# A change to a kernel

A Trainium2 kernel in Tile. Each change is traced through the code before it is run; then its result is given, and at the end why.

## The inputs

From the reference program:

~~~python
D_MODEL = 1024
BATCH = 1
SEQ = 256
DEPTH = 2
GRID_W = 64
CTX_LEN = 256
EPS = 1e-6
SSD_INNER = 1024
SSD_HEAD_DIM = 64
SSD_HEADS = SSD_INNER // SSD_HEAD_DIM
SSD_GROUPS = 4
SSD_HPG = SSD_HEADS // SSD_GROUPS
SSD_STATE = 128
SSD_CONV = 5
SSD_CHUNK = 128
SSD_CONV_DIM = SSD_INNER + 2 * SSD_GROUPS * SSD_STATE
ROPE_FREQS = SSD_STATE // 4
ROPE_BASE = 10000.0
NA_HEAD_DIM = 64
NA_WIDTH = 512
NA_HEADS = NA_WIDTH // NA_HEAD_DIM
NA_ROWS = 8
NA_COLS = 16
GM_WIDTH = 512
GM_GROUPS = 8
GM_GROUP_DIM = GM_WIDTH // GM_GROUPS
GM_CHUNK = 128
N_BRANCH = 3
FFN_HIDDEN = ((8 * D_MODEL + 3 * 256 - 1) // (3 * 256)) * 256
IN_SIZES = (SSD_INNER, SSD_CONV_DIM, 2 * SSD_HEADS, 3 * NA_WIDTH, 2 * GM_WIDTH, N_BRANCH * D_MODEL)
IN_WIDTH = sum(IN_SIZES)
kernel_name = 'hybrid_ssd_natten_gmlp_dit_block'
_first_inputs = setup_inputs
_narrow_inputs = setup_inputs
~~~

The reference program's inputs, by name, type and shape:

~~~text
x: float32 [1, 256, 1024]
c: float32 [1, 1024]
ctx: float32 [1, 256, 1024]
c_ctx: float32 [1024]
w_mod: float32 [2, 1024, 6144]
b_mod: float32 [2, 6144]
norm1: float32 [2, 1024]
w_in: float32 [2, 1024, 8736]
b_gate: float32 [2, 3072]
conv_w: float32 [2, 5, 2048]
conv_b: float32 [2, 2048]
a_log: float32 [2, 2, 16]
dt_bias: float32 [2, 2, 16]
d_skip: float32 [2, 16]
ssd_norm: float32 [2, 1024]
q_norm: float32 [2, 64]
k_norm: float32 [2, 64]
rpb: float32 [2, 8, 15, 31]
gm_norm: float32 [2, 512]
w_spatial: float32 [2, 8, 128, 128]
b_spatial: float32 [2, 8, 128]
w_branch_ssd: float32 [2, 1024, 1024]
w_branch_na: float32 [2, 512, 1024]
w_branch_gm: float32 [2, 512, 1024]
w_out: float32 [2, 1024, 1024]
norm2: float32 [2, 1024]
w_ffn_in: float32 [2, 1024, 5632]
w_ffn_out: float32 [2, 2816, 1024]
~~~

## The kernel

This version passes the check below. Parts that the changes do not touch are left out, as marked.

~~~python
from contextlib import ExitStack
import numpy as np
import concourse.bass as bass
import concourse.tile as tile
from concourse import mybir
from concourse._compat import with_exitstack
F32 = mybir.dt.float32
F32R = mybir.dt.float32r
BF16 = mybir.dt.bfloat16
AF = mybir.ActivationFunctionType
ALU = mybir.AluOpType
AX = mybir.AxisListType
MUL, ADD, SUB, MAX, MIN = ALU.mult, ALU.add, ALU.subtract, ALU.max, ALU.min
D = 1024
EPS = 1e-6
NL = 2
TOK = 512
NH = 158
FF = 22
NEG = -1.0e30
P_BMOD, P_N1, P_N2, P_BG, P_CB, P_CW, P_SN, P_GN, P_QN, P_KN, P_DS = (
    0, 48, 56, 64, 88, 104, 184, 192, 196, 197, 198)
NPV = 206
C_GT, C_LE, C_LT, C_GE, C_ONE, C_ID, C_MF, C_MB = (128 * i for i in range(8))
C_COS = 1024
C_SIN = 1280
C_ROW = 1536
C_BS = 1568
C_SP = 1600
NC_ = 1604
N_T = 61
N_W = 5
LA = 2
N_WARM = 34
N_Y = (2, 3)
R_SSD = (1.0, 1.0)
R_ATT = (0.85, 0.8)
R_MOD0 = 0.0
R_MOD = 0.48
R_MODF = 0.7
K_LOW = (4, 4)
DT = 0.5
F_A = 0.5
F_B = 1.0
A_T = (2, 3)
A_P = (4, 5)
KT = 4
R_SEL = 0
M_SEL = 2
L_SEL = 1
N_ST = 5
DT_Y = (5, 5)
L_W = (1, 1)
L_Y = (2, 2)
L_S = (1, 1)
G0 = (3, 3)
G1 = (2, 2)
A_N = (0.5, 0.5)
A_S = (0.5, 0.5)
C_A = (0, 0)
C_B = (1.0, 1.0)
C_C = (2.0, 2.0)
C_D = (0.5, 0.5)
C_E = (0.5, 0.5)
C_F = (0.5, 0.5)
D_0 = (2, 2)
D_1 = (3, 3)
Q_0 = (1, 1)
Q_1 = (0, 0)
Q_2 = (3, 3)
L_G = (4, 4)
Z_S = (1.0, 1.0)
Y_S = (0.5, 0.5)
M_S = (0.5, 0.5)
G_S = (0.5, 0.5)
F_LAG = (3, 3)
@with_exitstack
def kernel_body(ctx: ExitStack, tc: tile.TileContext, a, out):
    nc = tc.nc
    ctx.enter_context(tc.manual_schedule())
    PE, ACT, DVE, SP = nc.tensor, nc.scalar, nc.vector, nc.sync
    cpool = ctx.enter_context(tc.tile_pool(name="const", bufs=1))
    lpool = ctx.enter_context(tc.tile_pool(name="layer", bufs=2))
    tpool = ctx.enter_context(tc.tile_pool(name="t", bufs=N_T))
    rpool = ctx.enter_context(tc.tile_pool(name="raw", bufs=5))
    wpool = ctx.enter_context(tc.tile_pool(name="w", bufs=N_W))
    spool = ctx.enter_context(tc.tile_pool(name="small", bufs=6))
    pspool = ctx.enter_context(tc.tile_pool(name="ps", bufs=8, space=bass.MemoryType.PSUM))
    dpool = ctx.enter_context(tc.tile_pool(name="dram", bufs=1, space=bass.MemoryType.DRAM))
    cnt = [0]
    def nm(s):
        cnt[0] += 1
        return f"{s}{cnt[0]}"
    def T(s="t", dt=F32):
        return tpool.tile([128, TOK], dt, tag="t", name=nm(s))
    def S(s="s"):
        return pspool.tile([128, 512], F32, tag="p", name=nm(s))
    def small(w, tag, bufs=None):
        return spool.tile([128, w], F32, tag=tag, name=nm(tag), bufs=bufs)
    def mm(o, l, r, start=True, stop=True):
        PE.matmul(o, l, r, start=start, stop=stop)
    cst = cpool.tile([128, NC_], F32, name="cst")
    csil = cpool.tile([128, 2, D], F32, name="csil")
    csT = cpool.tile([128, 8, 32], F32, name="csT")
    scr = cpool.tile([128, D], BF16, name="scr")
    pv, rw = {}, {}
    def load_params(l):
        pv[l] = lpool.tile([128, NPV], F32, tag="pv", name=nm("pv"))
        rw[l] = lpool.tile([128, 64], F32, tag="rw", name=nm("rw"), bufs=1)
        SP.dma_start(out=pv[l], in_=a["pv"][l])
        SP.dma_start(out=rw[l], in_=a["rows"][l])
    epsb = cpool.tile([128, 1], F32, name="epsb")
    DVE.memset(epsb, EPS)
    eps4 = cpool.tile([128, 1], F32, name="eps4")
    DVE.memset(eps4, 4.0 * EPS)
    eps64 = cpool.tile([128, 1], F32, name="eps64")
    DVE.memset(eps64, 64.0 * EPS)
    idb = cpool.tile([128, 128], BF16, name="idb")
    mfb = cpool.tile([128, 256], BF16, name="mfb")
    sel = cpool.tile([128, 32], F32R, name="sel")
    selp = cpool.tile([128, 2, 2, 64], F32R, name="selp")
    lom = cpool.tile([128, 1], F32, name="lom")
    ident = cst[:, C_ID:C_ID + 128]
    ones = cst[:, C_ONE:C_ONE + 128]
    def U(c):
        return cst[:, c:c + 128]
    modr, modA1, modA2, modg1 = {}, {}, {}, {}
    def mod_new(l):
        modr[l] = lpool.tile([128, 48, 2], F32, tag="modr", name=nm("modr"))
        DVE.memset(modr[l], 0.0)
        modA1[l] = lpool.tile([128, 8, 2], F32, tag="modA1", name=nm("modA1"))
        modA2[l] = lpool.tile([128, 8, 2], F32, tag="modA2", name=nm("modA2"))
        modg1[l] = lpool.tile([128, 8, 2], F32, tag="modg1", name=nm("modg1"))
    def mod_fin(l, g, both):
        v0 = 0 if both else 1
        sl = modr[l][:, g * 8:(g + 1) * 8, v0:2]
        bm = pv[l][:, P_BMOD + g * 8:P_BMOD + g * 8 + 8].unsqueeze(2).to_broadcast([128, 8, 2 - v0])
        DVE.tensor_tensor(sl, sl, bm, ADD)
        if g in (1, 4):
            nrm = P_N1 if g == 1 else P_N2
            dst = (modA1 if g == 1 else modA2)[l][:, :, v0:2]
            DVE.scalar_tensor_tensor(
                dst, sl, 1.0, pv[l][:, nrm:nrm + 8].unsqueeze(2).to_broadcast([128, 8, 2 - v0]), ADD, MUL)
        if g == 2:
            DVE.tensor_scalar(modg1[l][:, :, v0:2], sl, 0.5, None, MUL)
    def mod_gen(items):
        seq = [(l, g * 8 + i, both) for l, g, both in items for i in range(8)]
        raws = []
        def load(n):
            l, ft, _ = seq[n]
            r = rpool.tile([128, D], F32, tag="raw", name=nm("wm"))
            SP.dma_start(out=r, in_=a["wmod"][l, ft])
            raws.append(r)
        load(0)
        yield
        for n, (l, ft, both) in enumerate(seq):
            for v in (1, 0) if both else (1,):
                DVE.scalar_tensor_tensor(scr, raws[n], 1.0, csil[:, v, :], MUL, MUL,
                                         accum_out=modr[l][:, ft, v:v + 1])
                if v and both:
                    yield
            if n + 1 < len(seq):
                load(n + 1)
            if ft % 8 == 7:
                mod_fin(l, ft // 8, both)
            yield
    class Stream:
        def __init__(self):
            self.raw, self.w = {}, {}
            self.nl = self.nh = self.ns = 0
            self.ahead = 0
        def load_to(self, n):
            while self.nl <= min(n, NL * NH - 1):
                r = rpool.tile([128, 1024], F32, tag="raw", name=nm("wr"))
                SP.dma_start(out=r, in_=a["ws"][self.nl])
                self.raw[self.nl] = r
                self.nl += 1
        def high(self, n):
            while self.nh <= min(n, NL * NH - 1):
                i = self.nh
                self.load_to(i)
                hi = wpool.tile([128, 1024], F32R, tag="hi", name=nm("hi"))
                lo = wpool.tile([128, 1024], F32R, tag="lo", name=nm("lo"))
                ACT.copy(hi, self.raw[i])
                self.w[i] = (hi, lo)
                self.w.pop(i - 12, None)
                self.nh += 1
        def low(self, n):
            while self.ns <= min(n, NL * NH - 1):
                i = self.ns
                self.high(i)
                hi, lo = self.w[i]
                DVE.tensor_tensor(lo, self.raw.pop(i), hi, SUB)
                self.ns += 1
                self.load_to(i + self.ahead)
        def get(self, idx, n=1, la=LA):
            h, k = divmod(idx, 8)
            self.high(h + la)
            self.low(h + la - (k < K_LOW[h // NH] and la > 0))
            hi, lo = self.w[h]
            return hi[:, k * 128:(k + n) * 128], lo[:, k * 128:(k + n) * 128]
    ws = Stream()
    pos = [0]
    def mm3(ps, wh, wl, ah, al, start, stop):
        mm(ps, wh, ah, start, False)
        mm(ps, wh, al, False, False)
        mm(ps, wl, ah, False, stop)
    def gemm(acts, c0, c1=512, la=LA):
        nk = len(acts)
        ps = S("g")
        for k, (ah, al, b) in enumerate(acts):
            wh, wl = ws.get(pos[0] + k, la=la)
            mm3(ps[:, c0:c1], wh, wl, ah[:, c0 - b:c1 - b], al[:, c0 - b:c1 - b], k == 0, k == nk - 1)
            if k % KT == KT - 1 or k == nk - 1:
                tick((k % KT + 1) / 4 * (c1 - c0) / 512)
        pos[0] += nk
        return ps
    def gemm_group(acts, nk, n, ranges, kmajor, pl=None, tk=True):
        pl = [S("g") for _ in range(n)]
        for r, (c0, c1) in enumerate(ranges):
            for k in range(nk):
                ah, al, b = acts(k, r)
                for m in range(n):
                    wh, wl = ws.get(pos[0] + (k * n + m if kmajor else m * nk + k),
                                    la=LA if kmajor else 1)
                    mm3(pl[m][:, c0:c1], wh, wl, ah[:, c0 - b:c1 - b], al[:, c0 - b:c1 - b], k == 0, k == nk - 1)
                if tk:
                    tick(n / 4 * (c1 - c0) / 512)
        pos[0] += nk * n
        return pl
    queues = {"ssd": [], "att": [], "mod": []}
    rate = {"ssd": 1.0, "att": 1.0, "mod": 0.3}
    debt = {"ssd": 0.0, "att": 0.0, "mod": 0.0}
    def step(q, n=1):
        while n > 0 and queues[q]:
            try:
                next(queues[q][0])
                n -= 1
            except StopIteration:
                queues[q].pop(0)
    def drain(q):
        while queues[q]:
            step(q)
    now = [0.0]
    pending = []
    def later(dt, fn):
        if dt:
            pending.append((now[0] + dt, fn))
        else:
            fn()
    def flush():
        while pending:
            pending.sort(key=lambda z: z[0])
            pending.pop(0)[1]()
    def tick(f=1.0):
        now[0] += f
        for z in sorted((z for z in pending if z[0] <= now[0] + 1e-6), key=lambda z: z[0]):
            pending.remove(z)
            z[1]()
        for q in ("ssd", "att", "mod"):
            debt[q] += rate[q] * f
            n = int(debt[q] + 1e-6)
            debt[q] -= n
            step(q, n)
    def split_act(src, c0, s, dt=None):
# ... lines 266 to 268 left out
        else:
            hi, lo = T(s + "h", F32R), T(s + "l", F32R)
        def low():
            DVE.tensor_tensor(lo, src[:, c0:], hi, SUB)
        def high():
            ACT.copy(hi, src[:, c0:])
            later(dt, low)
        later(dt, high)
        return hi, lo, c0
    dummy = cpool.tile([128, 1], F32, name="dummy")
    def table(func):
        ACT.activation(dummy, epsb, func)
    class SumSq:
        def __init__(self):
            self.acc, self.last, self.rs = T("acc"), None, None
        def add(self, src, k, c0, c1, dt=None):
            if k == 0:
                sq = self.acc
            elif k == 7:
                sq = self.last = self.last if self.last is not None else T("sq")
            else:
                sq = T("sq")
            def square():
                ACT.activation(sq[:, c0:c1], src[:, c0:c1], AF.Square)
                later(dt, total)
            def total():
                if 0 < k < 7:
                    DVE.tensor_tensor(self.acc[:, c0:c1], self.acc[:, c0:c1], sq[:, c0:c1], ADD)
            later(dt, square)
        def root(self, c0, c1, scale, bias):
            i0, i1 = c0 // 128, c1 // 128
            ps, self.st = S(), small(4, "rst")
            for i in range(i0, i1):
                sl = slice(i * 128, i * 128 + 128)
                mm(ps[:, i:i + 1], self.acc[:, sl], ones[:, 0:1], True, False)
                mm(ps[:, i:i + 1], self.last[:, sl], ones[:, 0:1], False, True)
            ACT.activation(self.st[:, i0:i1], ps[:, i0:i1], AF.Sqrt, scale=scale, bias=bias)
            DVE.reciprocal(self.st[:, i0:i1], self.st[:, i0:i1])
        def spread(self, c0, c1):
            if self.rs is None:
                self.rs = S("rs")
            for i in range(c0 // 128, c1 // 128):
                mm(self.rs[:, i * 128:i * 128 + 128], self.st[:, i:i + 1].to_broadcast([128, 128]), ident)
            return self.rs
    class MakeH:
        def __init__(self, x, rs, A, l, sh, h, c0, c1, b):
            self.v = x, rs, A, l, sh, h, c0, c1, b
            self.k, self.low = 0, None
        def to(self, k):
            x, rs, A, l, sh, h, c0, c1, b = self.v
            while self.k <= min(k, 7):
                k_ = self.k
                t = T("hx")
                hi, lo = (z[:, c0 - b:c1 - b] for z in h[k_][0:2])
                v = c0 // 256
                s = modr[l][:, sh * 8 + k_, v:v + 1]
                DVE.scalar_tensor_tensor(t[:, c0:c1], x[k_][:, c0:c1], A[l][:, k_, v:v + 1], rs[:, c0:c1], MUL, MUL)
                ACT.activation(hi, t[:, c0:c1], AF.Identity, bias=s)
                if self.low:
                    self.low()
                self.low = lambda lo=lo, t=t, hi=hi, s=s: DVE.scalar_tensor_tensor(lo, t[:, c0:c1], s, hi, ADD, SUB)
                self.k += 1
            if k >= 7 and self.low:
                self.low()
                self.low = None
    ALL, LAT, CTX = (0, 512), (256, 512), (0, 256)
    lat = slice(256, 512)
    class Scaled:
        def __init__(self, x, A, l, sh):
            self.v = x, A, l, sh
            self.y = []
        def add(self, dt=None):
            x, A, l, sh = self.v
            k = len(self.y)
            hi, lo = T("yh", F32R), T("yl", F32R)
            s, c = A[l][:, k, 1:2], modr[l][:, sh * 8 + k, 0:2]
            ACT.copy(hi[:, 256:258], c)
            def high():
                ACT.activation(hi[:, 0:256], x[k][:, lat], AF.Identity, scale=s)
                later(dt, low)
            def low():
                DVE.tensor_tensor(lo[:, 256:258], c, hi[:, 256:258], SUB)
                DVE.scalar_tensor_tensor(lo[:, 0:256], x[k][:, lat], s, hi[:, 0:256], MUL, SUB)
            later(dt, high)
            self.y.append((hi, lo, 0))
        def root(self, rs):
            self.rs = T("rsb")
            ACT.copy(self.rs[:, lat], rs[:, lat])
            return rs
        def norm(self, ps):
            t, c = T("yn"), small(1, "yc")
            DVE.tensor_copy(c, ps[:, 257:258])
            DVE.tensor_tensor(t[:, lat], ps[:, 0:256], self.rs[:, lat], MUL)
            return t, c
    mod_new(0)
    SP.dma_start(out=csT, in_=a["cT"])
    x = []
    for k in range(8):
        t = T("x")
        SP.dma_start(out=t, in_=a["xT"][:, k, :])
        x.append(t)
    for i0, i1 in ((C_ONE, C_MF), (C_ROW, C_BS)):
        SP.dma_start(out=cst[:, i0:i1], in_=a["cst"][:, i0:i1])
    DVE.memset(scr, 0.0)
    ps = S()
    for _ in range(N_WARM):
        mm(ps, scr[:, 0:128], scr[:, 0:512])
    ACT.activation(csT, csT, AF.Silu)
    table(AF.Sqrt)
    sqn = SumSq()
    for k in range(8):
        sqn.add(x[k], k, *ALL)
    wm1 = {}
    def start_load(k):
        wm1[k] = [T("wm") for _ in range(4)]
        for i, t in enumerate(wm1[k]):
            SP.dma_start(out=t, in_=a["wm1"][k, i])
    for k in range(N_ST):
        if k % 2 == 0:
            ws.load_to(k // 2)
        start_load(k)
        if k == 0:
            load_params(0)
    bm1 = cpool.tile([128, 8], F32, name="bm1")
    DVE.tensor_scalar(bm1, pv[0][:, P_BMOD + 8:P_BMOD + 16], 1.0, None, ADD)
    h = [(T("hh", F32R), T("hl", F32R), 0) for _ in range(8)]
    prow = {}
    def start_rows(k):
        ps = S()
        for c in range(8):
            q = c % 4
            mm(ps[32 * q:32 * q + 32, 0:256], csT[:, c, :], wm1[k][c // 2][:, (c % 2) * 256:(c % 2) * 256 + 256],
               c < 4, c >= 4)
        wm1.pop(k)
        prow[k] = T("rows")
        ACT.copy(prow[k][:, 0:256], ps[:, 0:256])
    def start_mod(k):
        ps, rows = S(), prow.pop(k)
        for i in (0, 1):
            mm(ps[:, 2 * i:2 * i + 2], rows[:, i * 128:i * 128 + 128], cst[:, C_ROW:C_ROW + 2])
        sh, A = modr[0][:, k, :], modA1[0][:, k, :]
        DVE.tensor_scalar(A, ps[:, 2:4], bm1[:, k:k + 1], pv[0][:, P_N1 + k:P_N1 + k + 1], ADD, MUL)
        DVE.tensor_scalar(sh, ps[:, 0:2], pv[0][:, P_BMOD + k:P_BMOD + k + 1], None, ADD)
        for v in (0, 1):
            sl = slice(v * 256, (v + 1) * 256)
            DVE.tensor_scalar(x[k][:, sl], x[k][:, sl], A[:, v:v + 1], sh[:, v:v + 1], MUL, ADD)
    def start_high(k):
        ACT.copy(h[k][0], x[k])
    def start_low(k):
        DVE.tensor_tensor(h[k][1], x[k], h[k][0], SUB)
    ws.high(0)
    sqn.root(0, 512, 1.0 / D, epsb)
    ws.low(0)
    rs = sqn.spread(0, 512)
    start_rows(0)
    pl = [S("g") for _ in range(4)]
    DVE.tensor_tensor(x[0], x[0], rs, MUL)
    start_mod(0)
    start_rows(1)
    start_high(0)
    DVE.tensor_tensor(x[1], x[1], rs, MUL)
    start_low(0)
    start_mod(1)
    start_high(1)
    for s in range(2, 10):
        if s + N_ST - 2 < 8:
            start_load(s + N_ST - 2)
            if (s + N_ST) % 2 == 0:
                ws.load_to((s + N_ST - 2) // 2)
        if s + N_ST - 2 >= 8:
            ws.load_to(min(s + N_ST - 6, 7))
        for m in range(4):
            if m == R_SEL and s < 8:
                start_rows(s)
            if m == 1:
                if s < 9:
                    start_low(s - 1)
                if s < 8:
                    DVE.tensor_tensor(x[s], x[s], rs, MUL)
            if m == M_SEL and s < 8:
                start_mod(s)
                start_high(s)
            if m == L_SEL and s % 2 == 1:
                ws.low((s - 1) // 2)
            wh, wl = ws.get((s - 2) * 4 + m, la=0 if s < 7 else 1)
            mm3(pl[m], wh, wl, h[s - 2][0], h[s - 2][1], s == 2, s == 9)
    pos[0] += 32
    ws.ahead = 3
    x = None
    xmid = dpool.tile([128, 8, TOK], F32, name="xmid")
    xend = dpool.tile([128, 8, 256], F32, name="xend")
    hctx = []
    for l in range(NL):
        last = l == NL - 1
        c0 = 256 if last else 0
        t0 = c0 // 128
        P = pv[l]
        def pcol(c, n=1):
            return P[:, c:c + n]
        DVE.tensor_scalar(pcol(P_BG, 120), pcol(P_BG, 120), 0.5, None, MUL)
        if last:
            def acts(k, r):
                if k == 7:
                    flush()
                if k == 2:
                    sqn.root(0, 512, 1.0 / D, epsb)
                elif k == 4:
                    rs = ysc.root(sqn.spread(0, 512))
                    hlat.append(MakeH(x, rs, modA1, 1, 0, h, 256, 512, 0))
                    hctx[:] = [MakeH(x, rs, modA1, 1, 0, h, 0, 256, 0)]
                if k >= 4:
                    if k % 2 == 0:
                        ws.low(pos[0] // 8 + (k + 4) // 2)
                    hlat[0].to((k - 4) * 2 + 1)
                return ysc.y[k]
            hlat = []
            pl = gemm_group(acts, 8, 4, ((0, 258),), True)
        u = []
        for i in range(4):
            if last:
                t, c = ysc.norm(pl[i])
                ACT.activation(t[:, lat], t[:, lat], AF.Gelu_apprx_tanh, bias=c)
            else:
                t = T("u")
                ACT.activation(t, pl[i], AF.Gelu_apprx_tanh)
            u.append(t)
        if not last:
            SP.dma_start(out=cst[:, 0:C_ONE], in_=a["cst"][:, 0:C_ONE])
            SP.dma_start(out=cst[:, C_MF:C_ROW], in_=a["cst"][:, C_MF:C_ROW])
            SP.dma_start(out=cst[:, C_BS:NC_], in_=a["cst"][:, C_BS:NC_])
            DVE.tensor_copy(idb, ident)
            DVE.tensor_copy(mfb, cst[:, C_MF:C_MF + 256])
            DVE.tensor_scalar(sel, cst[:, C_ROW:C_ROW + 32], -1.0, None, MUL)
            DVE.tensor_copy(selp, cst[:, C_SP:C_SP + 4].rearrange("p (a b) -> p a b", a=2).unsqueeze(3).to_broadcast(
                [128, 2, 2, 64]))
            DVE.tensor_reduce(out=lom, in_=cst[:, C_ROW + 4:C_ROW + 8], op=ADD, axis=AX.X)
            DVE.tensor_scalar(lom, lom, -1.0, None, MUL)
        def token_major(n0, evac, between=()):
            p0 = pos[0]
            pos[0] += 16
            between = list(between)
            for tp in range(n0 // 2, 2):
                ps = S("g")
                for i in (0, 1):
                    tt = tp * 2 + i
                    o = ps[:, i * 256:i * 256 + 256]
                    sl = slice(tt * 128, tt * 128 + 128)
                    for k in range(8):
                        wh, wl = ws.get(p0 + 2 * k, 2)
                        ah, al, _ = h[k]
                        mm(o, ah[:, sl], wh, k == 0, False)
                        mm(o, ah[:, sl], wl, False, False)
                        mm(o, al[:, sl], wh, False, k == 7)
                    tick()
                for i in (0, 1):
                    evac(tp * 2 + i, ps[:, i * 256:i * 256 + 256])
                if between:
                    between.pop(0)()
        ygm = []
        def gmlp():
            for _ in range(G0[l]):
                yield
            for j in range(4):
                ps = S()
                for i in range(t0, 4):
                    for q in (0, 1):
                        g = 2 * j + q
                        mm(ps[64 * q:64 * q + 64, i * 128:i * 128 + 128], vg[i][:, g * 64:g * 64 + 64],
                           wst[g // 4][:, (g % 4) * 128:(g % 4) * 128 + 128])
                y = T("gy")
                n = 4 - t0
                DVE.scalar_tensor_tensor(
                    y[:, c0:].rearrange("p (c t) -> p c t", t=128),
                    ps[:, c0:].rearrange("p (c t) -> p c t", t=128), pcol(P_GN + j),
                    bsb[:, j * 128:j * 128 + 128].unsqueeze(1).to_broadcast([128, n, 128]), MUL, ADD)
                DVE.tensor_tensor(y[:, c0:], y[:, c0:], u[j][:, c0:], MUL)
                ygm.append(split_act(y, c0, "yg", G_S[l]))
                for _ in range(G1[l]):
                    yield
        Bt, Ct, xs = [], [], []
        def conv(ps, m, b0):
            acc = T("xbc")
            pv3 = ps[:, b0:].rearrange("p (s t) -> p s t", t=256)
            av3 = acc[:, b0:].rearrange("p (s t) -> p s t", t=256)
            w = lambda j: pcol(P_CW + m * 5 + j)
            ACT.activation(acc[:, b0:], ps[:, b0:], AF.Identity, scale=w(2), bias=pcol(P_CB + m))
            def taps(*js):
                for j in js:
                    d = j - 2
                    o0, o1 = max(0, -d), 256 - max(0, d)
                    DVE.scalar_tensor_tensor(av3[:, :, o0:o1], pv3[:, :, o0 + d:o1 + d], w(j),
                                             av3[:, :, o0:o1], MUL, ADD)
            later(C_A[l], lambda: taps(0, 1))
            later(C_B[l], lambda: taps(3, 4))
            def silu():
                th = T("ct")
                ACT.activation(th[:, b0:], acc[:, b0:], AF.Tanh)
                later(C_D[l], lambda: finish(th))
            def finish(th):
                DVE.scalar_tensor_tensor(acc[:, b0:], th[:, b0:], 1.0, acc[:, b0:], ADD, MUL)
                if m >= 8:
                    later(C_E[l], lambda: rope(acc))
            later(C_C[l], silu)
            return acc
        def rope(t):
            sw = T("sw")
            for q in range(4):
                ACT.copy(sw[32 * q:32 * q + 32, 0:256], t[32 * (q ^ 1):32 * (q ^ 1) + 32, lat])
            DVE.tensor_tensor(t[:, lat], t[:, lat], cst[:, C_COS:C_COS + 256], MUL)
            def turned():
                DVE.tensor_tensor(sw[:, 0:256], sw[:, 0:256], cst[:, C_SIN:C_SIN + 256], MUL)
                DVE.tensor_tensor(t[:, lat], t[:, lat], sw[:, 0:256], ADD)
            later(C_F[l], turned)
        dtr = T("dtr")
        def dt_gemm():
            ps = S("g")
            for k0 in (0, 4):
                for p in (0, 1):
                    for q in range(4):
                        k = k0 + q
                        mm(ps[32 * q:32 * q + 32, :], wdt[:, k * 32:k * 32 + 32], h[k][p].bitcast(F32),
                           k0 + p == 0, k0 + p == 5)
            ACT.copy(dtr, ps)
        def conv_tile(i):
            b = c0 if 4 <= i < 8 else 0
            ps = gemm(h, b)
            (Bt if i < 4 else Ct if i < 8 else xs).append(conv(ps, (8 + i) % 16, b))
        dtt = lpool.tile([128, 4, 32], F32, tag="dtt", name=nm("dtt"), bufs=1)
        nF = lpool.tile([128, 2, 2, 2, 2, 16], F32, tag="nF", name=nm("nF"), bufs=1)
        eS = lpool.tile([128, 2, 2, 16], F32, tag="eS", name=nm("eS"), bufs=1)
        Rt = {}
        def dt_gen():
            for _ in range(D_0[l]):
                yield
            ps = S()
            for i in range(4):
                mm(ps[:, i * 32:(i + 1) * 32], dtr[:, i * 128:(i + 1) * 128], cst[:, C_ROW:C_ROW + 32])
            W = T("dtw")
            raw, e, s, s2 = (W[:, i * 128:i * 128 + 128] for i in range(4))
            W2 = T("dtw")
            p, dn = W2[:, 0:128], W2[:, 128:256]
            A = W2[:, 256:288]
            r3 = raw.rearrange("p (i h) -> p i h", h=32)
            DVE.tensor_tensor(r3, ps[:, 0:128].rearrange("p (i h) -> p i h", h=32),
                              rw[l][:, 0:32].unsqueeze(1).to_broadcast([128, 4, 32]), ADD)
            DVE.scalar_tensor_tensor(e, raw, -1.0, raw, MUL, MIN)
            yield
            yield
            ACT.activation(e, e, AF.Exp)
            ACT.activation(A, rw[l][:, 32:64], AF.Exp)
            DVE.tensor_scalar(dn, e, 2.0, None, ADD)
            DVE.reciprocal(dn, dn)
            DVE.tensor_tensor(s, e, dn, MUL)
            DVE.tensor_tensor(s2, s, s, MUL)
            cs = [2.0 / (2 * k + 1) for k in range(1, 9)]
            DVE.tensor_scalar(p, s2, cs[7], None, MUL)
            for c in cs[6::-1]:
                DVE.scalar_tensor_tensor(p, p, c, s2, ADD, MUL)
            DVE.scalar_tensor_tensor(p, p, 2.0, s, ADD, MUL)
            dflat = dtt.rearrange("p i h -> p (i h)")
            DVE.scalar_tensor_tensor(dflat, raw, 0.0, p, MAX, ADD)
            aa, na = W2[:, 384:512], T("na")
            a3 = aa.rearrange("p (i h) -> p i h", h=32)
            n3 = na[:, 0:128].rearrange("p (i h) -> p i h", h=32)
# ... lines 633 to 678 left out
            R, RA = T("R", F32R), T("RA", F32R)
# ... lines 680 to 693 left out
        def ssd_due():
            clock[0] += 1
            due.sort(key=lambda z: z[0])
            while due and due[0][0] <= clock[0]:
                due.pop(0)[1]()
        def ssd_group(g):
# ... lines 700 to 739 left out
            def states():
                ps = S()
                for st in (0, 1):
                    mm(ps, xt0[st][:, 256:384], xw[st], st == 0, st == 1)
                ACT.copy(state, ps)
            due.append((clock[0] + L_S[l], states))
            def xtok(s_, st, hh):
                if s_ == 0:
                    return xt0[st][:, hh * 64:hh * 64 + 64]
                return xt1[:, st * 256 + hh * 64:st * 256 + hh * 64 + 64]
# ... lines 750 to 765 left out
            def weights(s_, hd, ef, eb):
                W = T("W")
# ... lines 768 to 770 left out
                STT = DVE.scalar_tensor_tensor
# ... lines 772 to 780 left out
            def yout(s_, pr, W, ex):
                ps = S()
                for st in (0, 1):
                    for q in (0, 1):
                        mm(ps[64 * q:64 * q + 64, 0:256], xtok(s_, st, 2 * pr + q),
                           W[q][:, st * 256:st * 256 + 256], st == 0, st == 1)
                xx = xs[2 * g + pr][:, s_ * 256:s_ * 256 + 256]
                DVE.scalar_tensor_tensor(xx, xx, pcol(P_DS + 2 * g + pr), ps[:, 0:256], MUL, ADD)
                if s_:
                    DVE.tensor_tensor(xx, xx, ex[:, 0:256], ADD)
                    DVE.tensor_tensor(xx, xx, ex[:, 256:512], ADD)
            def carried(pr):
                pa, pc = S(), S()
                mm(pa, selp[32 * g:32 * g + 32, pr].rearrange("k a b -> k (a b)"), Rt["A"][32 * g:32 * g + 32, :])
                for d in (0, 1):
                    mm(pc[:, d * 256:d * 256 + 256],
                       state[:, d * 256 + pr * 128:d * 256 + pr * 128 + 128], Ct[g][:, lat])
                ex = T("ex")
                ACT.activation(ex, pa, AF.Exp)
                due.append((clock[0] + 1, lambda: DVE.tensor_tensor(ex, ex, pc, MUL)))
                return ex
# ... lines 802 to 811 left out
        def ssd_end():
            while due:
                yield
                ssd_due()
            queues["att"].append(attention())
# ... lines 817 to 827 left out
        def qk_tile(j, kind):
            b = 0 if kind == "k" else c0
            ps = gemm(h, b)
            t, sq = T(kind), T("sq")
            ACT.copy(t[:, b:], ps[:, b:])
            ACT.activation(sq[:, b:], ps[:, b:], AF.Square)
            qsq[kind, j] = sq
            qk[kind, j] = t
# ... lines 836 to 877 left out
                def rest():
                    ACT.copy(Q[o, c0:], q[p, c0:])
                    DVE.tensor_tensor(K[o], k[p], K[p].bitcast(F32), SUB)
                    DVE.tensor_tensor(lo[p, c0:], q[p, c0:], Q[p, c0:].bitcast(F32), SUB)
# ... lines 882 to 886 left out
            def bias_load(hd):
                for n in (2 * hd, 2 * hd + 1):
                    biases[n] = ring[n % 4]
                    SP.dma_start(out=ring[n % 4][:, 256:512], in_=a["rpb"][l, n // 2, n % 2])
            def product(ps, hd, q0, n):
                Q, lo, K, p = st[hd]
                mm(ps, Q[:, q0:q0 + 128], K[:, 0:n], True, False)
                mm(ps, lo[p, q0:q0 + 128], K[p, 0:n], False, True)
# ... lines 895 to 906 left out
                def rest():
                    DVE.reciprocal(st_[:, 6:8], st_[:, 4:6])
                    for qt in (0, 1):
                        DVE.tensor_scalar(pr[qt], pr[qt], st_[:, 6 + qt:7 + qt], None, MUL)
# ... lines 911 to 924 left out
                def rest():
                    DVE.reciprocal(st_[:, 6:8], st_[:, 4:6])
                    for qt in (0, 1):
                        sl = slice(qt * 256, qt * 256 + 256)
                        DVE.tensor_scalar(p[:, sl], p[:, sl], st_[:, 6 + qt:7 + qt], None, MUL)
# ... lines 930 to 944 left out
            def pv_out(s_, j, pts):
                ps = S()
                nk = 4 if s_ else 2
                for kt in range(nk):
                    for q in (0, 1):
                        hd = 2 * j + q
                        mm(ps[64 * q:64 * q + 64, 0:256], va[kt][:, hd * 64:hd * 64 + 64],
                           pts[q][kt // 2][:, (kt % 2) * 256:(kt % 2) * 256 + 256], kt == 0, kt == nk - 1)
                hi, lo, b = yna[j]
                sl = slice(s_ * 256 - b, s_ * 256 + 256 - b)
                ACT.copy(hi[:, sl], ps[:, 0:256])
                DVE.tensor_tensor(lo[:, sl], ps[:, 0:256], hi[:, sl], SUB)
# ... lines 957 to 987 left out
        def vg_half(half):
            def ev(i, o):
                ACT.activation(vg[i][:, half * 256:half * 256 + 256], o, AF.Gelu_apprx_tanh)
                if half:
                    sq = T("sq")
                    ACT.activation(sq, vg[i], AF.Square, accum_out=gss[:, i:i + 1])
                elif last:
                    hctx[0].to((i - 2) * 4 + 3)
            token_major(t0, ev)
        rate.update(ssd=R_SSD[l], att=1.0, mod=R_MOD0)
# ... lines 998 to 1010 left out
        def v_half(half, between):
            def ev(i, o):
                ACT.copy(va[i][:, half * 256:half * 256 + 256], o)
            token_major(0, ev, between)
# ... lines 1015 to 1031 left out
        def gate_tile(br, m):
            ps = gemm(h, c0)
            th = T("th")
            ACT.activation(th[:, c0:], ps[:, c0:], AF.Tanh, scale=0.5, bias=pcol(P_BG + br * 8 + m))
            return th
        def branch_tile(acts, th, m, first):
            ps = gemm(acts, c0)
            if first:
                mixed.append(T("mix"))
                DVE.scalar_tensor_tensor(mixed[m][:, c0:], th[:, c0:], 1.0, ps[:, c0:], ADD, MUL)
            else:
                DVE.scalar_tensor_tensor(th[:, c0:], th[:, c0:], 1.0, ps[:, c0:], ADD, MUL)
                DVE.tensor_tensor(mixed[m][:, c0:], mixed[m][:, c0:], th[:, c0:], ADD)
        def gated_branch(br, acts, first, lag, ready=None, done=None):
            th = {}
            for m in range(8 + lag):
                if m < 8:
                    th[m] = gate_tile(br, m)
                if m == lag and ready:
                    ready()
                if m >= lag:
                    branch_tile(acts, th.pop(m - lag), m - lag, first)
                    if done:
                        done(m - lag)
# ... lines 1056 to 1066 left out
        def ssd_norm():
            yield
            yield
            sqy.root(c0, 512, 1.0 / D, eps4)
            table(AF.Tanh)
            yield
            rs = sqy.spread(c0, 512)
            yield
            for j in range(8):
                DVE.scalar_tensor_tensor(xs[j][:, c0:], xs[j][:, c0:], pcol(P_SN + j), rs[:, c0:], MUL, MUL)
                yssd.append(split_act(xs[j], c0, "ys", Y_S[l]))
                yield
        def na_ready():
            drain("att")
            flush()
            queues["ssd"].append(ssd_norm())
        rate.update(ssd=1.0)
        gated_branch(1, yna, False, F_LAG[l], ready=na_ready)
        mx = []
        def ssd_ready():
            drain("ssd")
            flush()
        def mix_done(m):
            mx.append(split_act(mixed[m], c0, "mx", M_S[l] if m < 7 else None))
            if m == 6:
                ws.low(pos[0] // 8 + 3)
        gated_branch(0, yssd, False, 1, ready=ssd_ready, done=mix_done)
        h = None
        flush()
        table(AF.Sqrt)
        x2, sq2 = [], SumSq()
        for m in range(8):
            xm = T("xm")
            if not last:
                SP.dma_start(out=xm, in_=a["xT"][:, m, :])
            else:
                SP.dma_start(out=xm[:, lat], in_=xend[:, m, :])
            x2.append(xm)
        def residual(xm, ps, gcol, m, r0, r1, sq, turn=False, dt=None):
            for v in (1, 0) if turn else (0, 1):
                if v * 256 < r0 or v * 256 >= r1:
                    continue
                sl = slice(v * 256, v * 256 + 256)
                DVE.scalar_tensor_tensor(xm[:, sl], ps[:, sl], gcol(m, v), xm[:, sl], MUL, ADD)
            if sq:
                sq.add(xm, m, r0, r1, dt)
        def g1(m, v):
            return modg1[l][:, m, v:v + 1]
        h2 = []
        for k in range(8):
            if last:
                t = T("hp", F32R)
                h2.append((t[:, 0:256], t[:, 256:512], 256))
            else:
                h2.append((T("hh", F32R), T("hl", F32R), 0))
        pl = gemm_group(lambda k, r: mx[k], 8, 3, ((c0, 512),), False)
        for m in range(3):
            residual(x2[m], pl[m], g1, m, c0, 512, sq2)
        ysc = Scaled(x2, modA2, l, 3)
        for m in range(3, 8):
            ps = gemm(mx, c0)
            residual(x2[m], ps, g1, m, c0, 512, sq2, m == 7, dt=DT if m < 7 else None)
            for _ in range(2 if m < 6 else 1):
                ysc.add(DT if m < 7 else None)
        drain("mod")
        def acts2(k, r):
            if k == 1:
                sq2.root(c0, 512, 1.0 / D, epsb)
                table(AF.Silu)
            elif k == 3:
                rs = ysc.root(sq2.spread(c0, 512))
                hctx.append(MakeH(x2, rs, modA2, l, 3, h2, 256, 512, c0))
                if not last:
                    hctx.append(MakeH(x2, rs, modA2, l, 3, h2, 0, 256, 0))
            elif k > 3:
                hctx[-1].to(k - 4)
            if k in (2, 5):
                ws.low(pos[0] // 8 + 2 + k // 4)
            if k == 7:
                flush()
            return ysc.y[k]
        def swiglu(pa, pb, r0, r1, scaled, st):
            s, t = st
            if scaled:
                (ta, ca), (tb, cb) = (ysc.norm(p) for p in (pa, pb))
                ACT.activation(s[:, r0:r1], ta[:, r0:r1], AF.Silu, bias=ca)
                later(F_A, lambda: DVE.scalar_tensor_tensor(t[:, r0:r1], tb[:, r0:r1], cb, s[:, r0:r1], ADD, MUL))
            else:
                ACT.activation(s[:, r0:r1], pa[:, r0:r1], AF.Silu)
                DVE.tensor_tensor(t[:, r0:r1], s[:, r0:r1], pb[:, r0:r1], MUL)
            if r0 == c0:
                f.append(split_act(t, c0, "f", F_B if scaled else None))
        f = []
        hctx.clear()
        sts = []
        p0 = pos[0]
        for j in range(N_Y[l]):
            sts.append((T("s"), T("f")))
            if j == 0:
                pl = gemm_group(acts2, 8, 2, ((0, 258),), False)
            else:
                pl = []
                for i in (0, 1):
                    pl.append(gemm(ysc.y, 0, 258, LA if last else 1 - i))
                    hctx[-1].to(4 * j + 2 * i - 1)
            swiglu(*pl, 256, 512, True, sts[j])
        hctx[-1].to(7)
        ysc = None
        if not last:
            pos[0] = p0
            for j in range(N_Y[l]):
                pl = []
                for i in (0, 1):
                    pl.append(gemm(h2, 0, 256))
                    hctx[0].to(4 * j + 2 * i + 1)
                swiglu(*pl, 0, 256, False, sts[j])
            for i in range(8):
                SP.dma_start(out=xmid[:, i, :], in_=x2[i])
            load_params(l + 1)
            mod_new(l + 1)
            queues["mod"].append(mod_gen([(l, 5, True), (l + 1, 0, True), (l + 1, 1, True)]
                                         + [(l + 1, g, False) for g in (2, 3, 4, 5)]))
            rate.update(mod=R_MODF)
        for j in range(len(f), FF):
            pa = gemm(h2, c0)
            pb = gemm(h2, c0)
            swiglu(pa, pb, c0, 512, False, (T("s"), T("f")))
        h2 = None
        table(AF.Sqrt)
        def g2(m, v):
            return modr[l][:, 40 + m, v:v + 1]
        if not last:
            sqn = SumSq()
            xn = []
            def xload(m):
                xm = T("xr")
                SP.dma_start(out=xm, in_=xmid[:, m, :])
                xn.append(xm)
            xload(0)
            for m in range(8):
                if m == 7:
                    drain("mod")
                    ysc = Scaled(xn, modA1, l + 1, 0)
                    ps = S("g")
                    for k in range(FF):
                        wh, wl = ws.get(pos[0] + k)
                        mm3(ps, wh, wl, f[k][0], f[k][1], k == 0, k == FF - 1)
                        tick(0.25)
                        if k % 2 and 3 <= k < 17:
                            ysc.add(0.5)
                    pos[0] += FF
                else:
                    ps = gemm(f, 0)
                    xload(m + 1)
                residual(xn[m], ps, g2, m, 0, 512, sqn, m == 7)
                SP.dma_start(out=xend[:, m, :], in_=xn[m][:, lat])
            x = xn
            h = [(T("hh", F32R), T("hl", F32R), 0) for _ in range(8)]
            ysc.add()
        else:
            for m in range(8):
                ps = gemm(f, 256)
                o = T("o")
                DVE.scalar_tensor_tensor(o[:, lat], ps[:, lat], g2(m, 1), x2[m][:, lat], MUL, ADD)
                SP.dma_start(out=out[:, m, :], in_=o[:, lat])
def _constants():
    i = np.arange(128)
    t, s = i[:, None], i[None, :]
    c = np.zeros((128, NC_), np.float32)
    c[:, C_GT:C_GT + 128] = t > s
    c[:, C_LE:C_LE + 128] = t <= s
    c[:, C_LT:C_LT + 128] = t < s
    c[:, C_GE:C_GE + 128] = t >= s
    c[:, C_ONE:C_ONE + 128] = 1.0
    c[:, C_ID:C_ID + 128] = t == s
    c[:, C_MF:C_MF + 128] = np.where(t <= s, 0.0, NEG)
    c[:, C_MB:C_MB + 128] = np.where(t >= s, 0.0, NEG)
    for v in range(8):
        c[:, C_BS + v] = i // 64 == v % 2
    for v in range(4):
        c[:, C_SP + v] = (i % 32 < 8) & (i % 4 == v)
    tok = np.arange(256)
    fr = np.power(np.float32(10000.0), -np.arange(32, dtype=np.float32) / np.float32(32)).astype(np.float32)
    ang = np.where((i < 64)[:, None], (tok // 64)[None, :], (tok % 64)[None, :]).astype(np.float32) * fr[i % 32][:, None]
    c[:, C_COS:C_COS + 256] = np.cos(ang)
    c[:, C_SIN:C_SIN + 256] = np.sin(ang) * np.where((i // 32) % 2 == 0, -1.0, 1.0)[:, None]
    for v in range(32):
        c[:, C_ROW + v] = i % 32 == v
    return c
def _tiles(w):
    k, m = w.shape
    return w.reshape(k // 128, 128, m // 128, 128).transpose(2, 1, 0, 3)
def _layout(inp):
    f = {k: np.asarray(v) for k, v in inp.items()}
    A = {}
    xc = np.concatenate([f["ctx"][0], f["x"][0]], 0)
    A["xT"] = np.ascontiguousarray(xc.T.reshape(8, 128, TOK).transpose(1, 0, 2))
    A["cvec"] = np.ascontiguousarray(np.broadcast_to(np.stack([f["c_ctx"], f["c"][0]])[None], (128, 2, D)))
    A["cst"] = _constants()
    ct = np.zeros((128, 8, 32), np.float32)
    ct[:, :, 0] = f["c_ctx"].reshape(8, 128).T
    ct[:, :, 1] = f["c"][0].reshape(8, 128).T
    A["cT"] = ct
    w1 = f["w_mod"][0][:, 0:2 * D].reshape(4, 2, 128, 2, 8, 128)
    A["wm1"] = np.ascontiguousarray(w1.transpose(4, 0, 2, 1, 3, 5)).reshape(8, 4, 128, 512)
    A["wmod"] = np.ascontiguousarray(f["w_mod"].transpose(0, 2, 1)).reshape(NL, 48, 128, D)
    col = lambda v: v.reshape(-1, 128).T
    pvs, rows, wss, wdts, wst, bsb, rpb = [], [], [], [], [], [], []
    dup = np.arange(128) % 64
    tok = np.arange(256)
    r, c = tok // 64, tok % 64
    cs = np.clip(c - 8, 0, 48)
    ok = (c[None, :] >= cs[:, None]) & (c[None, :] < cs[:, None] + 16)
    ri = r[None, :] - r[:, None] + 7
    ci = np.clip(c[None, :] - c[:, None] + 15, 0, 30)
    for l in range(NL):
        p = np.zeros((128, NPV), np.float32)
        p[:, P_BMOD:P_BMOD + 48] = col(f["b_mod"][l])
        p[:, P_N1:P_N1 + 8] = col(f["norm1"][l])
        p[:, P_N2:P_N2 + 8] = col(f["norm2"][l])
        p[:, P_BG:P_BG + 24] = col(f["b_gate"][l])
        p[:, P_CB:P_CB + 16] = col(f["conv_b"][l])
        p[:, P_CW:P_CW + 80] = f["conv_w"][l].reshape(5, 16, 128).transpose(2, 1, 0).reshape(128, 80)
        p[:, P_SN:P_SN + 8] = col(f["ssd_norm"][l])
        p[:, P_GN:P_GN + 4] = col(f["gm_norm"][l])
        p[:, P_QN] = f["q_norm"][l][dup]
        p[:, P_KN] = f["k_norm"][l][dup]
        p[:, P_DS:P_DS + 8] = col(np.repeat(f["d_skip"][l], 64))
        pvs.append(p)
        rr = np.concatenate([f["dt_bias"][l].reshape(-1), f["a_log"][l].reshape(-1)])
        rows.append(np.broadcast_to(rr[None], (128, 64)))
        w = f["w_in"][l]
        z, xbc, dt, qkv, uv, gt = np.split(w, np.cumsum([1024, 2048, 32, 1536, 1024])[:5], axis=1)
        wdts.append(dt.reshape(8, 128, 32).transpose(1, 0, 2).reshape(128, 256))
        seq = []
        def feat(m):
            seq.append(_tiles(m).transpose(1, 0, 2, 3).reshape(128, -1, 1024).transpose(1, 0, 2))
        def toks(m):
            for j in range(m.shape[1] // 256):
                b = m[:, j * 256:(j + 1) * 256].reshape(2, 4, 128, 256).transpose(0, 2, 1, 3)
                seq.append(b.reshape(2, 128, 1024))
        def gated(g, wb, lag):
            gt_, bt_ = _tiles(g), _tiles(wb)
            parts = []
            for m in range(8 + lag):
                if m < 8:
                    parts.append(gt_[m].reshape(128, -1))
                if m >= lag:
                    parts.append(bt_[m - lag].reshape(128, -1))
            seq.append(np.concatenate(parts, 1).reshape(128, -1, 1024).transpose(1, 0, 2))
        ut = _tiles(uv[:, 0:512])
        seq.append(ut.transpose(1, 2, 0, 3).reshape(128, 4, 1024).transpose(1, 0, 2))
        toks(uv[:, 512:])
        for g in range(4):
            for j, i in enumerate((8 + g, 12 + g, 2 * g, 2 * g + 1)):
                feat(xbc[:, i * 128:i * 128 + 128])
                if g < 2:
                    i = (512, 0)[g] + j * 128
                    feat(qkv[:, i:i + 128])
                elif j == 0:
                    toks(qkv[:, 512 + g * 256:768 + g * 256])
        gated(gt[:, 2048:], f["w_branch_gm"][l], 1)
        feat(z)
        gated(gt[:, 1024:2048], f["w_branch_na"][l], F_LAG[l])
        gated(gt[:, 0:1024], f["w_branch_ssd"][l], 1)
        feat(f["w_out"][l])
        fi = _tiles(f["w_ffn_in"][l]).reshape(2, FF, 128, 1024).transpose(1, 0, 2, 3).reshape(2 * FF, 128, 1024)
        seq.append(fi)
        feat(f["w_ffn_out"][l])
        wss.append(np.concatenate(seq, 0))
        assert wss[-1].shape == (NH, 128, 1024)
        wst.append(f["w_spatial"][l].transpose(2, 0, 1).reshape(128, 1024))
        bb = np.repeat(f["b_spatial"][l], 64, axis=0).reshape(4, 128, 128)
        bsb.append(bb.transpose(1, 0, 2).reshape(128, 512))
        b = f["rpb"][l][:, ri, ci]
        b = np.where(ok[None], b, np.float32(NEG)).astype(np.float32)
        rpb.append(b.reshape(8, 2, 128, 256))
    for k, v in dict(pv=pvs, rows=rows, wdt=wdts, wsT=wst, bsb=bsb, rpb=rpb).items():
        A[k] = np.ascontiguousarray(np.stack(v))
    A["ws"] = np.ascontiguousarray(np.concatenate(wss, 0))
    return A
def _build(nc, arrays):
    aps = {k: nc.dram_tensor(f"in_{k}", v.shape, mybir.dt.from_np(v.dtype), kind="ExternalInput").ap()
           for k, v in arrays.items()}
    out = nc.dram_tensor("out_0", (128, 8, 256), F32, kind="ExternalOutput").ap()
    with tile.TileContext(nc) as tc:
        kernel_body(tc, aps, out)
def kernel(**inputs):
    import concourse.bacc as bacc
    from concourse.bass_utils import run_bass_kernel_spmd
    arrays = _layout(inputs)
    nc = bacc.Bacc("TRN2", target_bir_lowering=False, num_devices=1)
    _build(nc, arrays)
    r = run_bass_kernel_spmd(nc, [{f"in_{k}": v for k, v in arrays.items()}], core_ids=[0])
    o = r.results[0]["out_0"]
    return np.ascontiguousarray(o.transpose(2, 1, 0).reshape(1, 256, D))
~~~

## The check

Each version is built for the chip and then run in the instruction-level simulator with its race detector on. The run must end, and the outputs must be finite and agree with the reference within bounds. A version can fail by a data race, a semaphore race, a deadlock, NaN or inf, wrong values, a read of memory that it has not written, or a refusal by the build. The simulator fills memory that was never written with NaN and refuses most reads of bytes that still belong to an earlier tile. Tile gives a tile its slot at its first write; tiles of one tag take their slots in the order in which the code first writes them, while other ready work may be reordered; a deadlock over slots is found when the kernel is built. The race detector takes semaphore waits and drains, with what follows from them, as order. Queue order serves between TensorE's matmuls and transposes, except in the row-tile case below; on another engine it does not order a compute instruction's write after an earlier compute instruction's read, whatever the distance. It also counts as data races, when nothing orders them, two engines on one PSUM bank and 32-partition quadrant, reads included; two matmuls from different row tiles of one tiling mode into one bank and quadrant; and two Pool instructions in which different Q7 cores both read or both write the same 16 partitions, the cores being counted from each operand's start partition. A wait on an engine's compute instruction covers its earlier compute instructions. Most reads of SBUF or PSUM bytes last written under another tensor's name are refused, padding included.

## Change 1, to the kernel above

~~~diff
--- before.py
+++ after.py
@@ -48,6 +48,11 @@
 R_SEL = 0
 M_SEL = 2
 L_SEL = 1
+U_A = 17
+U_B = 21
+U_C = 2
+U_D = 3
+U_S = 4
 N_ST = 5
 DT_Y = (5, 5)
 L_W = (1, 1)
@@ -472,14 +477,14 @@
                     flush()
                 if k == 2:
                     sqn.root(0, 512, 1.0 / D, epsb)
-                elif k == 4:
+                elif k == U_S:
                     rs = ysc.root(sqn.spread(0, 512))
                     hlat.append(MakeH(x, rs, modA1, 1, 0, h, 256, 512, 0))
                     hctx[:] = [MakeH(x, rs, modA1, 1, 0, h, 0, 256, 0)]
-                if k >= 4:
-                    if k % 2 == 0:
-                        ws.low(pos[0] // 8 + (k + 4) // 2)
-                    hlat[0].to((k - 4) * 2 + 1)
+                if k in (U_C, U_D):
+                    ws.low(pos[0] // 8 + (4 if k == U_C else 5))
+                if k >= U_S:
+                    hlat[0].to((k - U_S) * 8 // (8 - U_S))
                 return ysc.y[k]
             hlat = []
             pl = gemm_group(acts, 8, 4, ((0, 258),), True)
@@ -1214,6 +1219,8 @@
                         tick(0.25)
                         if k % 2 and 3 <= k < 17:
                             ysc.add(0.5)
+                        if k in (U_A, U_B):
+                            ws.low((pos[0] + FF) // 8 + (2 if k == U_A else 3))
                     pos[0] += FF
                 else:
                     ps = gemm(f, 0)
~~~

### Trace

1. The diff, hunk by hunk.
 - Constants: U_A=17, U_B=21, U_C=2, U_D=3, U_S=4 are added; no memory.
 - `acts` in the `if last:` branch: the spread/MakeH block is keyed on `k == U_S`. `ws.low` moves from k=4,6 to k=2,3. The argument of `hlat[0].to` becomes `(k - U_S) * 8 // (8 - U_S)`. Touched: tags "hi", "lo" (5 slots each), "raw" (5 slots), and the eight h pairs plus the "hx" temporaries in tag "t".
 - End of layer 0, m == 7: `ws.low` is called at k=17 and k=21. Touched: tags "hi", "lo", "raw".

2. The stream position at m == 7. NH=158, so layer 1 starts at index 1264 and `pos[0]` is 1264-22 = 1242 there. At k=17 the index is 1259, h=157, remainder 3. `get` gives high(159), and since 3 < K_LOW[0]=4, low(158). The new call is `ws.low(1264 // 8 + 2)` = low(160). At k=21 the index is 1263, h=157, remainder 7, and the new call is low(161). These are layer 1's third and fourth weight tiles.

3. Can the early hi/lo tiles overwrite weights still in use, or wait on a later matmul? Tile 160 takes the slot of 155. Tile 155 covers indices 1240 to 1247, so its last reader is k=5 of m == 7, issued before k=17. Tile 161 takes the slot of 156, indices 1248 to 1255, last reader k=13, before k=21. Tile 157, still being read, keeps its slot. Neither a stale read nor a wait on a later matmul arises.

4. Raw slots over the same calls. low(158) has run `self.load_to(i + self.ahead)` with ahead=3, so 161 is loaded. In low(160), i=159: subtract, then load 162 into the slot of 157, whose copy and subtraction are both issued. Then i=160: high, subtract, load 163 into the slot of 158, also finished. At k=21, load 164 takes the slot of 159, finished. The mod stream shares tag "raw", but `drain("mod")` runs at the top of m == 7, so its raws have no readers left to issue. SP waits for earlier DVE and ACT work. This closes.

5. The `ws.low` move in layer 1. `pos[0] // 8` is 158. The group is kmajor with n=4, so tile 158 serves k=0,1; 159 serves k=2,3; 160 serves k=4,5; 161 serves k=6,7. At k=2 the call is low(162), using the slot of 157, whose readers ended in layer 0. At k=3 it is low(163), using the slot of 158, whose last matmuls belong to k=1 and precede the `acts(3, r)` call. Raw loads 165 and 166 reuse slots of 160 and 161, both already subtracted. The next `get` for tile 162 then finds it made. No cycle.

6. The `k == U_S` condition with U_S=4 is the old condition. `sqn.root` at k=2 still precedes `sqn.spread` at k=4, and `MakeH(x, rs, modA1, 1, 0, h, 256, 512, 0)` exists before `.to`. Nothing moves there.

7. The new `.to` argument, worked out for each k:
 - k=4: 0*8//4 = 0
 - k=5: 8//4 = 2
 - k=6: 16//4 = 4
 - k=7: 24//4 = 6
 The replaced formula gave 1, 3, 5, 7. Is index 7 still reached?

8. `to` runs `while self.k <= min(k, 7)`. After k=4, self.k=1; after k=5, self.k=3; after k=6, self.k=5; at k=7 the argument is 6, so indices 5 and 6 run and self.k=7. Index 7 does not run in `acts`. The low half also lags by one: each trip issues the previous `self.low()` and stores its own. After index 6 the stored lambda, the write of h[6][1] columns 256 to 511, is still pending. It would be issued by the trip of index 7, which the argument 6 does not run; `if k >= 7 and self.low` is not satisfied by 6 either.

9. Does the `flush()` at k == 7 in `acts` supply it? It handles `pending`, which holds closures from `later`. MakeH's low lives in `self.low` and is not in that list; the call also comes before `.to(6)`. It does not help.

10. Does another printed line complete hlat? `hlat` is local to this branch and appears again in no printed line after `pl = gemm_group(acts, 8, 4, ((0, 258),), True)`. `hctx[0]` is a different object over columns 0 to 256. Its calls, `hctx[0].to((i - 2) * 4 + 3)`, sit in `ev` of `vg_half`, after matmuls, and write context columns only. Lines 957 to 987 are left out; what they hold is not assumed.

11. Who reads first? `vg_half(0)` calls `token_major(t0, ev)` with t0=2, so tp=1 and tt=2, columns 256 to 383. For k=6, `mm(o, al[:, sl], wh, False, k == 7)` reads h[6][1]. For k=7, `mm(o, ah[:, sl], wh, k == 0, False)` reads h[7][0], then h[7][1]. The h tiles of layer 1 are fresh: `h = [(T("hh", F32R), T("hl", F32R), 0) for _ in range(8)]`, a bare `T` that writes nothing. Before this read, h[7][0], h[7][1] and h[6][1] have had no write at all: the latent columns are missed as in step 8, and the context columns come later from `ev`. They have not even been given a slot by a write, and slots of tag "t" have carried other tiles since the kernel began.

12. Could this appear as NaN or as wrong values instead? The read precedes any output, and the check refuses most reads of bytes last written under another tile's name. A slotless or unwritten operand is met at the read itself, before a comparison with the reference. It depends on no timing.

13. Weighing. The prefetch moves in both places close on slots, raws and order. The changed progress formula stops at 6 where the consumers need 7 and the trailing flush. The forecast is a read of never-written h tiles in layer 1's first token-major product, certain on every schedule unless an unseen line completes hlat.

Verdict before the run: it reads memory that it has not written, or goes out of bounds (chance of passing: 3 in 100).

### Result

The version read memory that it had not written, or went out of bounds.

~~~text
RuntimeError: Attempt to read data for sbuf tensor hl1655_8863 (id: 1300) accessed memory that's potentially conflicting with
  - sq1641_8847 (line 100, id: 1286)
~~~

## Trying a fix

Step 8 found it. Counting names, `hl1655` is `h[6][1]`: the sixteen `h` tiles start at 1642, after `sq1641`, whose bytes were met and to which line 100 belongs. The `.to` argument must end at 7; adding one before scaling and subtracting one after supplies that.

~~~diff
--- before.py
+++ after.py
@@ -485,5 +485,5 @@
                     ws.low(pos[0] // 8 + (4 if k == U_C else 5))
                 if k >= U_S:
-                    hlat[0].to((k - U_S) * 8 // (8 - U_S))
+                    hlat[0].to((k - U_S + 1) * 8 // (8 - U_S) - 1)
                 return ysc.y[k]
             hlat = []
~~~

With `U_S` at 4 the arguments become 1, 3, 5, 7, so all eight latent pairs are made and the last low half is issued before `token_major` reads them. No tile is added, and tag "t" keeps its former order. The remaining risk is the earlier `ws.low` calls, now run past for the first time; the counts for tiles 160 to 163 leave each reused hi, lo and raw slot with its readers already issued. Chance of passing: 93 in 100.

The patched version passed the check.

The run confirms the cure (not run on a chip): 1, 3, 5, 7 adds no order and keeps both prefetch moves, giving up only the 0, 2, 4 pace. `hlat[0].to(7)` after `gemm_group`, not tried, would also complete the tiles before their first printed reader. "No tile is added" omits one `T("hx")`, absent from the failing version. "Now run past for the first time" is false: the refused read came after product k=0, which reads tile 162. With `U_S` at 4 the patched version differs from the kernel before the change only in where `ws.low` is called, so its run tested the prefetch alone.

## Why change 1 failed

The rule that decides the case is the check's: most reads of bytes that still belong to an earlier tile are refused, this matmul's among them. `MakeH.to` issues each low half one trip late, and the last one only under `if k >= 7 and self.low`, so the producer is complete only when its argument reaches 7. Before the change, `(k - 4) * 2 + 1` reached 7 at k=7. On a chip (not run) the matmuls would multiply stale bytes, since no instruction writes these latent columns: the results would be harmed too.

The trace in hindsight. The forecast was right. Step 8 decided it, with the values of step 7 and the first reader of step 11, and these hold. The refused tile fits step 11's order: h[6][1] is read before h[7][0]. Step 10 left lines 957 to 987 open, and step 11 assumed the first `vg_half` call, whose line is not printed; the result settles that nothing completed h[6][1] before its read. The prefetch moves of steps 2 to 5 stay in the patched version, so the check found no fault in them there. No second fault showed.

To carry over. When the schedule formula of an incremental producer is rewritten, evaluate it at the last trip and check that it reaches the final index, or that another call does before the first reader, including any trailing half that only that index issues.
